# A change to a kernel

A Trainium2 kernel in raw Bass. Each change is traced through the code before it is run; then its result is given, and at the end why.

## The inputs

From the reference program:

~~~python
D_MODEL = 1024
BATCH = 1
SEQ = 512
DEPTH = 1
F32 = jnp.float32
CHUNK = 64
N_BRANCH = 4
BRANCH_WIDTH = D_MODEL
EPS = 1e-6
SSM_HEAD_DIM = 64
SSM_HEADS = BRANCH_WIDTH // SSM_HEAD_DIM
SSM_GROUPS = 4
SSM_STATE = 128
SSM_CONV = 4
SSM_XBC = BRANCH_WIDTH + 2 * SSM_GROUPS * SSM_STATE
LRU_BLOCKS = 16
LRU_BLOCK = BRANCH_WIDTH // LRU_BLOCKS
LRU_CONV = 4
LRU_C = 8.0
RET_HEADS = 8
RET_QK_DIM = 64
RET_V_DIM = BRANCH_WIDTH // RET_HEADS
RET_QK = RET_HEADS * RET_QK_DIM
ROPE_BASE = 10000.0
RWKV_HEAD = 64
RWKV_HEADS = BRANCH_WIDTH // RWKV_HEAD
RWKV_W_LORA = 64
RWKV_A_LORA = 64
RWKV_G_LORA = 128
RWKV_IN = 3 * BRANCH_WIDTH + RWKV_W_LORA + RWKV_A_LORA + RWKV_G_LORA
RWKV_LN_EPS = 64e-5
D_FF = 256 * ((8 * D_MODEL // 3 + 255) // 256)
FFN_CONV = 3
IN_SPLITS = (BRANCH_WIDTH, SSM_XBC, SSM_HEADS,
             BRANCH_WIDTH, BRANCH_WIDTH,
             RET_QK, RET_QK, BRANCH_WIDTH, BRANCH_WIDTH,
             RWKV_IN,
             N_BRANCH * D_MODEL)
def setup_inputs(seed=0):
    out = dict(first_inputs(seed))
    for name, value in second_inputs(seed + 1).items():
        if name != "x":
            out[name + "_2"] = value
    return out
def setup_inputs(seed=0):
    import zlib
    import numpy as np
    out = dict(_drawn_inputs(seed))
    spreads = {}
    factors = {'mix_norm_2': 8.0,
     'w_in_2': 5.684,
     'a_cmp_pos_k_2': 8.0,
     'a_cmp_w1_k_2': 8.0,
     'a_cmp_w2_k_2': 8.0,
     'a_cmp_pos_v_2': 8.0,
     'a_cmp_w1_v_2': 8.0,
     'a_cmp_w2_v_2': 8.0,
     'b_sinks_2': 64.0,
     'c_q_norm_2': 8.0,
     'c_w_q_up_2': 8.0,
     'c_kv_norm_2': 8.0,
     'c_w_kv_up_2': 8.0,
     'w_branch_gate_2': 8.0,
     'w_branch_a_2': 7.421,
     'w_branch_b_2': 8.0,
     'w_branch_c_2': 8.0,
     'w_out_2': 5.061,
     'ffn_norm_2': 52.82,
     'ple_norm_2': 64.0,
     'w_ple_gate_2': 39.464,
     'p_2': 8.0,
     'w_ple_proj_2': 8.0}
    for name, (base, spread) in spreads.items():
        noise = np.random.default_rng([zlib.crc32(name.encode()), seed]).standard_normal(out[name].shape)
        drawn = base * np.exp(spread * noise) if base else spread * noise
        out[name] = __import__('jax').numpy.asarray(drawn.astype(out[name].dtype))
    for name, factor in factors.items():
        out[name] = (out[name] * factor).astype(out[name].dtype)
    return out
~~~

## The kernel

This version passes the check below. Parts that the changes do not touch are left out, as marked.

~~~python
from contextlib import ExitStack
import numpy as np
import concourse.bass as bass
from concourse import mybir
F32 = mybir.dt.float32
F32R = mybir.dt.float32r
BF16 = mybir.dt.bfloat16
I32 = mybir.dt.int32
ALU = mybir.AluOpType
ACT = mybir.ActivationFunctionType
AXX = mybir.AxisListType.X
MUL, ADD, SUB, MAXOP, MINOP = ALU.mult, ALU.add, ALU.subtract, ALU.max, ALU.min
S = 512
# ... lines 14 to 16 left out
NSPL = 3
# ... lines 18 to 106 left out
OWN = ("own",)
# ... lines 108 to 119 left out
    def up(self, name, *key, by=1):
        s = self.semaphore(name)
        self.count[name] += by
        if key:
            self.here(name, *key)
        return s, by
# ... lines 126 to 128 left out
    def due(self, e, *keys):
        need = {}
        for k in keys:
            if k is OWN:
                name, v = e, self.count[e]
            elif k is None or self.known is None:
                continue
            else:
                name, v = k[0], self.known[k]
            if v > self.passed[e].get(name, 0):
                need[name] = max(v, need.get(name, 0))
        self.passed[e].update(need)
        return [(self.semaphore(n), v) for n, v in need.items()]
class Ring:
    def __init__(self, slots, known, after=()):
        self.slots, self.after = slots, list(after)
        self.known = known
        self.n, self.held = 0, set()
        self.at, self.before, self.freed = {}, {}, {}
# ... lines 148 to 160 left out
    def of(self, *key):
        return self.slots[self.at.get(key, 0) if self.known is None else self.known[0][key]]
# ... lines 163 to 167 left out
    def free(self, key, *done):
        assert key not in self.freed, key
        self.freed[key] = done
class Weights:
# ... lines 172 to 196 left out
    def ahead(self, e, key):
        last = min(len(self.plan), (self.place[key] if key else -1) + NSPL + 1)
# ... lines 199 to 257 left out
def build(nc, T, known=None):
    with ExitStack() as ctx:
        D = Done(nc, ctx, known and known["done"])
        up, due, here = D.up, D.due, D.here
        rings = {}
        def ring(name, slots, after=()):
# ... lines 264 to 267 left out
        TT, TS, STT = nc.vector.tensor_tensor, nc.vector.tensor_scalar, nc.vector.scalar_tensor_tensor
        VCP, REC, RED = nc.vector.tensor_copy, nc.vector.reciprocal, nc.vector.tensor_reduce
        SCAN, VSET = nc.vector.tensor_tensor_scan, nc.vector.memset
        GTT, GTS, GCP = nc.gpsimd.tensor_tensor, nc.gpsimd.tensor_scalar, nc.gpsimd.tensor_copy
        ACTV = nc.scalar.activation
        MM, TR = nc.tensor.matmul, nc.tensor.transpose
# ... lines 274 to 279 left out
        def bc(ap, n):
            return ap.unsqueeze(2).to_broadcast([ap.shape[0], ap.shape[1], n])
        def bmid(ap, n):
            return ap.unsqueeze(1).to_broadcast([ap.shape[0], n, ap.shape[1]])
        def r3(ap, n):
            return ap.rearrange("p (a b) -> p a b", b=n)
        def pairs(c, name, n):
            return list(zip(tiles(sb(c, name + "h", n * S, dt=F32R)), tiles(sb(c, name + "l", n * S, dt=F32R))))
        PS = ring("ps", [ctx.enter_context(nc.psum_tensor("ps%d" % i, [128, S], F32))[:, :] for i in range(7)])
        PL = ctx.enter_context(nc.psum_tensor("psl", [128, S], F32))[:, :]
        PT, CT, DP, X = sb(ctx, "PT", NPAR), sb(ctx, "CT", NCON), sb(ctx, "DP", 68), sb(ctx, "X", 8 * S)
# ... lines 291 to 307 left out
        with ExitStack() as c1:
            with ExitStack() as c3:
                U = pairs(c3, "u", 8)
# ... lines 311 to 341 left out
        with ExitStack() as c1:
            XS, BC, DT, ACF = sb(c1, "XS", 8 * S), sb(c1, "BC", 8 * S), sb(c1, "DT", S, 16), sb(c1, "AC", S)
            AC, TK = ACF[0:16, :], sb(c1, "TK", 5 * 64)
# ... lines 345 to 347 left out
            with ExitStack() as c4:
                MMt, XD, XE = tiles(sb(c4, "MM", 4 * S)), sb(c4, "XD", 1024), sb(c4, "XE", 1024)
# ... lines 350 to 353 left out
            dtT, acT, lastb, dte, ea = (r3(TK[:, 64 * i:64 * i + 64], 16) for i in range(5))
# ... lines 355 to 503 left out
        def tensor_program(pe):
# ... lines 505 to 616 left out
            def prep(c, blk):
# ... lines 618 to 634 left out
                b3 = r3(bank("bt", c, blk), 128)
# ... lines 636 to 638 left out
                b3 = r3(bank("vt", c, blk), 128)
# ... lines 640 to 642 left out
                b3 = r3(bank("x", c, blk, 0)[:, 0:256], 64)
# ... lines 644 to 650 left out
                for l in range(1, 6):
                    b3 = r3(bank("p", c, blk, l)[:, 0:256], 64)
# ... lines 653 to 658 left out
                    b3 = r3(bank("x", c, blk, l)[:, 0:256], 64)
# ... lines 660 to 664 left out
                    if l < 5:
                        b3 = r3(bank("y", c, blk, l)[:, 0:256], 64)
# ... lines 667 to 670 left out
            def seq(c):
# ... lines 672 to 674 left out
                b3 = r3(bank("R", c), 64)
# ... lines 676 to 686 left out
                b3 = r3(bank("U", c), 64)
# ... lines 688 to 694 left out
                if c < 7:
                    b3 = r3(bank("S", c), 64)
# ... lines 697 to 701 left out
                b3 = r3(bank("O", c), 64)
# ... lines 703 to 1162 left out
            def mla(l):
# ... lines 1164 to 1178 left out
                def side(name, step):
                    if name[0] == "out":
                        out_side(name, step)
                    elif step < 4:
                        hi, lo = W.views(wv)
                        b, cs = bank(st, "v", step), slice(128 * step, 128 * step + 128)
# ... lines 1185 to 1232 left out
        def scalar_program(act):
            def load(dst, name, src, *key):
                act.dma_start(dst, src).then_inc(*up(name, "ld", *key, by=16))
            def split_hi(n):
                for need in due("act", ("wr%d" % (n % NRAW), n), ("pe", "w", n - NSPL) if n >= NSPL else None):
                    act.wait_ge(*need)
                ACTV(W.pair_of(n)[0], W.raw_of(n), ACT.Copy).then_inc(*up("act", "whi", n))
# ... lines 1240 to 1247 left out
            def rw():
# ... lines 1249 to 1251 left out
                ACTV(DP[0:16, 53:54], P("ssm_a_log")[0:16], ACT.Exp).then_inc(*up("act", "alog"))
# ... lines 1253 to 1255 left out
                for j in range(8):
                    for need in due("act", ("x%d" % (j // 2), "ld")):
                        act.wait_ge(*need)
                    ACTV(U[j][0], Xt[j], ACT.Identity, bias=ZERO, scale=ha["w"](j)).then_inc(*up("act", "hi", "ha", j))
# ... lines 1260 to 1272 left out
                evac(("ss", "ha", 0), km, ACT.Sqrt, ("rt", "ha"), scale=1.0 / 1024, bias=EPSC)
                def shift(i, mu, out):
                    for need in due("act", ("pe", "rw", i), ("dve", "rr", i) if i < EARLY else None):
                        act.wait_ge(*need)
                    ACTV(out, PS.of("rw", i), ACT.Identity, bias=ZERO,
                         scale=DP[:, mu:mu + 1]).then_inc(*up("act", "sh", i))
# ... lines 1279 to 1286 left out
                def square_kk(j):
                    for need in due("act", ("dve", "sh", 2 + j), ("pe", "kk", j - 2) if j >= 2 else None):
                        act.wait_ge(*need)
                    ACTV((rec, Lc)[j % 2], Xt[j], ACT.Square, scale=P("rwkv_k_k", j)).then_inc(*up("act", "kk", j))
                for j in range(8):
# ... lines 1292 to 1295 left out
                    ACTV(Ha[j][0], Yt[4 + j % 3], ACT.Copy).then_inc(*up("act", "hi", "hb", j))
# ... lines 1297 to 1306 left out
                ACTV(BSR[0:16, :], Pp[0:16, :], ACT.Copy).then_inc(*up("act", "rnh"))
                def first_kr(j):
                    for need in due("act", ("dve", "kn", j)):
                        act.wait_ge(*need)
                    ACTV(KR5[:, j, :, 0, 0], r3(rec, 64)[:, :, 0], ACT.Copy).then_inc(*up("act", "kr", j))
                for j in range(8):
# ... lines 1313 to 1320 left out
                    evac(("bw", j), rec, ACT.Sigmoid, ("w", j), bias=P("rwkv_w0", j))
                    evac(("ba", j), at_, ACT.Sigmoid, ("a", j), bias=P("rwkv_a0", j))
                    for need in due("act", OWN):
                        act.wait_ge(*need)
                    ACTV(km, at_, ACT.Identity, bias=DP[:, 42 + j:43 + j],
                         scale=P("rwkv_k_a", j)).then_inc(*up("act", "ka", j))
# ... lines 1327 to 1330 left out
                    ACTV(Pp, Lc, ACT.Exp, scale=-KAPPA).then_inc(*up("act", "pp", j))
                    for need in due("act", OWN):
                        act.wait_ge(*need)
                    ACTV(PC3[:, j, :], r3(Pp, 64)[:, :, 63], ACT.Copy).then_inc(*up("act", "pc", j))
                    ACTV(Pi, Lc, ACT.Exp, scale=KAPPA).then_inc(*up("act", "pi", j))
# ... lines 1336 to 1339 left out
            def prep(c, blk):
                cols, js = slice(256 * blk, 256 * blk + 256), slice(4 * blk, 4 * blk + 4)
                BT, UV = BTs[c % 2], UVs[c % 2]
                if c == 0 and blk == 1:
                    for need in due("act", ("pe", "rk", 7)):
                        act.wait_ge(*need)
                    ACTV(BSR[0:16, :], PL[0:16, :], ACT.Copy).then_inc(*up("act", "bsh"))
# ... lines 1347 to 1349 left out
                for i, lo, sl in halves:
                    key, bl = ("gram", c, blk, i), slice(64 - lo, 128 - lo)
                    for need in due("act", ("dve", "gt", c, blk, i)):
                        act.wait_ge(*need)
                    ACTV(r3(NC_[:, cols], 64)[sl, :, :], r3(PS.of(*key), 128)[bl, :, 0:64],
                         ACT.Copy).then_inc(*up("act", "nc", c, blk, i))
# ... lines 1356 to 1358 left out
                ACTV(BT[:, js, :], r3(PS.of("bt", c, blk), 128), ACT.Copy).then_inc(*up("act", "bt", c, blk))
                PS.free(("bt", c, blk), ("act", "bt", c, blk))
                b3, th = r3(PS.of("vt", c, blk), 128), slice(64 * (c % 2), 64 * (c % 2) + 64)
                for need in due("act", ("pe", "vt", c, blk)):
                    act.wait_ge(*need)
                for i, lo, sl in halves:
                    ACTV(UV[sl, js, i, :], b3[th, :, lo:lo + 64], ACT.Copy).then_inc(*up("act", "vt", c, blk, i))
# ... lines 1366 to 1368 left out
                for l in range(1, 6):
                    for need in due("act", ("pe", "p", c, blk, l)):
                        act.wait_ge(*need)
                    ACTV(P1[:, cols], PS.of("p", c, blk, l)[:, 0:256], ACT.Copy).then_inc(*up("act", "p1", c, blk, l))
# ... lines 1373 to 1375 left out
            def seq(c):
                evac(("R", c), RS, ACT.Copy, ("rs", c))
                yield
                b3 = r3(PS.of("U", c), 64)
                for need in due("act", ("pe", "U", c)):
                    act.wait_ge(*need)
                for i, lo, sl in halves:
                    ul = slice(64 - lo, 128 - lo)
                    ACTV(UVs[c % 2][ul, :, i, :], b3[ul, :, :], ACT.Copy, scale=-1.0).then_inc(*up("act", "uv", c, i))
# ... lines 1385 to 1388 left out
                ACTV(o3[:, :, c * 64:(c + 1) * 64], r3(PS.of("O", c), 64), ACT.Copy).then_inc(*up("act", "o", c))
                PS.free(("O", c), ("act", "o", c))
            def post():
# ... lines 1392 to 1394 left out
                def hn_hi(j):
                    for need in due("act", ("dve", "sc", "hn", j)):
                        act.wait_ge(*need)
                    ACTV(H[j][0], rtmp[j % 4], ACT.Copy).then_inc(*up("act", "hi", "hn", j))
# ... lines 1399 to 1406 left out
                ACTV(sqt[0][0:16, :], PL[0:16, :], ACT.Sqrt, bias=LNEPS[0:16], scale=1.0 / 64).then_inc(*up("act", "vr"))
# ... lines 1408 to 1411 left out
                ACTV(BSR[0:16, :], sqt[0][0:16, :], ACT.Copy).then_inc(*up("act", "vrh"))
                here("act", "end", "po")
            def merge(m, before):
# ... lines 1415 to 1424 left out
                for j in range(8):
                    for need in due("act", ("dve", *result(m, j))):
                        act.wait_ge(*need)
                    if m:
                        ACTV(yp[j][0], Yt[j], ACT.Copy).then_inc(*up("act", "hi", st, j))
                    else:
                        ACTV(yp[j][0], Yt[j], ACT.Identity, bias=ZERO,
                             scale=P("ssm_norm", j)).then_inc(*up("act", "hi", st, j))
# ... lines 1433 to 1440 left out
                if m == 0:
# ... lines 1442 to 1452 left out
                    evac(("ss", "mn", 0), MR, ACT.Sqrt, ("rt", "mn"), scale=1.0 / 1024, bias=EPSC)
                for j in range(8):
# ... lines 1455 to 1460 left out
                    if m == 2:
                        for need in due("act", ("dve", "mt", st, j)):
                            act.wait_ge(*need)
                        ACTV(mp[j][0], Mt[j], ACT.Copy).then_inc(*up("act", "hi", "wo", j))
                here("act", "end", st)
            def softplus(x, tmp4, tag):
# ... lines 1467 to 1470 left out
                ACTV(e, e, ACT.Exp, scale=-1.0).then_inc(*up("act", "spe", tag))
                for need in due("act", ("dve", "spu", tag)):
                    act.wait_ge(*need)
                ACTV(l, u, ACT.Ln).then_inc(*up("act", "spl", tag))
            def mamba():
                hi("dt", 0)
                for need in due("act", *ends("m3")):
                    act.wait_ge(*need)
                for need in due("act", ("pe", "dt", 0)):
                    act.wait_ge(*need)
                ACTV(DT, PS.of("dt", 0)[0:16, :], ACT.Identity,
                     bias=P("ssm_dt_bias")[0:16]).then_inc(*up("act", "dt"))
                PS.free(("dt", 0), ("act", "dt"))
                for need in due("act", OWN):
                    act.wait_ge(*need)
                softplus(DT, sp4, "dt")
                for j in range(16):
                    out = xt[j] if j < 8 else bct[j - 8]
                    hi("mam", j)
                    for need in due("act", ("pe", "mam", j)):
                        act.wait_ge(*need)
                    ACTV(out, PS.of("mam", j), ACT.Identity, bias=P("ssm_conv_b", j),
                         scale=P("ssm_conv_w", 48 + j)).then_inc(*up("act", "cv", "mam", j))
                    for need in due("act", ("dve", "cv", "mam", j)):
                        act.wait_ge(*need)
                    ACTV(out, out, ACT.Silu).then_inc(*up("act", "xbc", j))
                for j in range(8):
                    hi("mam", 16 + j)
                    evac(("mam", 16 + j), Yt[j], ACT.Silu, ("zs", j))
# ... lines 1500 to 1509 stand in the diff
                    if c:
                        for need in due("act", ("dve", "hs", c - 1, 1)):
                            act.wait_ge(*need)
                    ACTV(CD, lastb[:, c, :], ACT.Exp).then_inc(*up("act", "cd", c))
                    if c == 0:
                        for need in due("act", ("dve", "dtT", 1)):
                            act.wait_ge(*need)
                        ACTV(ea, acT, ACT.Exp).then_inc(*up("act", "ea"))
                    for need in due("act", ("pe", "xd", c, 1)):
                        act.wait_ge(*need)
                    for j in range(8):
                        ins = ACTV(xs3[:, j, 128 * c:128 * c + 128], xs3[:, j, 128 * c:128 * c + 128], ACT.Copy,
                                   scale=P("ssm_d", j))
                    ins.then_inc(*up("act", "dx", c))
                here("act", "end", "ms")
            def lru():
                for need in due("act", *ends("m0")):
                    act.wait_ge(*need)
                def gates(j):
                    evac(("lbd", j, 0), ra[j], ACT.Sigmoid, ("ra", j), bias=P("lru_b_a", j))
                    evac(("lbd", j, 1), iu[j], ACT.Sigmoid, ("iu", j), bias=P("lru_b_i", j))
                for j in range(8):
                    hi("lx", j)
                    if j:
                        gates(j - 1)
                    for need in due("act", ("pe", "lx", j)):
                        act.wait_ge(*need)
                    ACTV(xc[j], PS.of("lx", j), ACT.Identity, bias=P("lru_conv_b", j),
                         scale=P("lru_conv_w", 24 + j)).then_inc(*up("act", "cv", "lx", j))
# ... lines 1539 to 1545 left out
                for j in range(8):
                    for need in due("act", ("act", "ra", j)):
                        act.wait_ge(*need)
                    ACTV(lt[j], ra[j], ACT.Tanh, scale=LP[:, 8 + j:9 + j]).then_inc(*up("act", "lt", j))
                    for need in due("act", OWN):
                        act.wait_ge(*need)
                    ACTV(ra[j], ra[j], ACT.Exp, scale=LP[:, j:j + 1]).then_inc(*up("act", "la", j))
# ... lines 1553 to 1567 left out
            def ret():
# ... lines 1569 to 1571 left out
                for j in range(8):
# ... lines 1573 to 1575 left out
                    evac(("rqk", j), rtm[j % 2], ACT.Copy, ("rqk", j))
                for g in range(2):
                    for kg in range(4):
                        hi("rv%d" % g, "w", kg)
                    for c in range(4):
                        evac(("rv%d" % g, c), RV[:, c, 512 * g:512 * g + 512], ACT.Copy, ("rv%d" % g, c))
                for h in range(8):
# ... lines 1583 to 1585 left out
                    ACTV(Yt[h], PS.of("ry", h), ACT.Copy).then_inc(*up("act", "ry", h))
                    PS.free(("ry", h), ("act", "ry", h))
                here("act", "end", "rs")
                for j in range(8):
                    hi("rg", j)
                    evac(("rg", j), RG[j], ACT.Silu, ("rg", j))
                    if j == 0:
                        for need in due("act", ("pe", "rsq", 7), ("dve", "vr1")):
                            act.wait_ge(*need)
                        ACTV(VRr[0:16, :], PL[0:16, :], ACT.Sqrt, bias=EPSC[0:16], scale=1.0 / 128).then_inc(*up("act", "rvr"))
                    if j == 1:
                        for need in due("act", ("dve", "rvr")):
                            act.wait_ge(*need)
                        ACTV(VR2[0:16, :], VRr[0:16, :], ACT.Copy).then_inc(*up("act", "rvh"))
                here("act", "end", "rt")
            def into(nm, j, x):
# ... lines 1602 to 1604 left out
                if tag == "z0":
                    ACTV(sq[2 + j % 2], Xt[j], ACT.Square, scale=P("norm_final", j)).then_inc(*up("act", "sq2", tag, j))
                ACTV(sq[j % 2], Xt[j], ACT.Square).then_inc(*up("act", "sq", tag, j))
                if nm["w"]:
                    ACTV(nm["outs"][j][0], Xt[j], ACT.Identity, bias=ZERO, scale=nm["w"](j)).then_inc(*up("act", "hi", tag, j))
            def total(nm):
                tag = nm["tag"]
                if tag == "z0":
# ... lines 1613 to 1615 left out
                    evac(("ss", tag, 0), RF, ACT.Sqrt, ("rf",), scale=1.0 / 1024, bias=EPSC)
                else:
                    evac(("ss", tag, 0), RR, ACT.Sqrt, ("rt", tag), scale=1.0 / 1024, bias=EPSC)
# ... lines 1619 to 1629 left out
            def ffn(st, dst, here_nm, nm, beside):
                for half in range(2):
                    for i in range(22):
# ... lines 1633 to 1640 left out
                        if st == "ff":
# ... lines 1642 to 1649 left out
                            ACTV(s, PS.of(*key), ACT.Identity, bias=P("ffn_conv_b", c),
                                 scale=P("ffn_conv_w", 88 + c)).then_inc(*up("act", "cv", *key))
# ... lines 1652 to 1666 left out
            def half_hi(st, half, dst, k, q):
# ... lines 1668 to 1670 left out
                ACTV(dst[k][0], s, ACT.Copy).then_inc(*up("act", "hi", (st, half), k))
            def rope_tables():
                for _ in range(2):
                    yield
                for i in range(2):
# ... lines 1676 to 1684 left out
                    ACTV(cos, ang[2], ACT.Sin, scale=-1.0, bias=HP).then_inc(*up("act", "cos", i))
            def compress(l):
                def block(n):
                    for need in due("act", ("dve", "kbs", l, n)):
                        act.wait_ge(*need)
                    ACTV(KBp[0], KBx[l], ACT.Copy).then_inc(*up("act", "kb", l, n))
                block(0)
                yield
                for n in range(2):
# ... lines 1694 to 1701 left out
                    evac(("kct", l, n), HD, ACT.Copy, ("hd", l, n), cols=128)
# ... lines 1703 to 1706 left out
            def z_proj(l, before):
# ... lines 1708 to 1714 left out
                for j in range(18):
# ... lines 1716 to 1718 left out
                    if j not in PLAIN:
                        for need in due("act", ("dve", "rope", st, j - 2) if j - 2 in ROPED else None):
                            act.wait_ge(*need)
                        evac((st, j), tmp2[j % 2], ACT.Copy, ("cp", st, j), scale=0.125 if 5 <= j < 13 else 1.0)
# ... lines 1723 to 1728 left out
                for kg in range(4):
# ... lines 1730 to 1734 left out
                    if kg == 1:
                        for need in due("act", ("pe", "nr", l), ("dve", "rt", l)):
                            act.wait_ge(*need)
                        ACTV(r3(RTC, 16)[:, :, 1:3], r3(PS.of("nr", l)[:, 0:8], 2), ACT.Sqrt, bias=EPSC,
                             scale=1.0 / 256).then_inc(*up("act", "nr", l))
                        PS.free(("nr", l), ("act", "nr", l))
                for c in range(4):
# ... lines 1742 to 1745 left out
                    ACTV(VG[:, c, 0:128], b[:, 256:384], ACT.Identity, bias=ZERO, scale=r)
                    ACTV(VG[:, c, 128:152], b[:, 384:408], ACT.Sigmoid, scale=r).then_inc(*up("act", "zt", l, c))
                    PS.free((st + "t", c), ("dve", "vt", l, c))
                hi(st + "t", "w", 3)
                ACTV(TDUM[1], ZERO, ACT.Exp)
                here("act", "end", st)
            def attend(l, jobs, side):
                for what, *x in attention_steps(jobs):
                    if what == "first":
# ... lines 1755 to 1759 left out
                        ins = ACTV(job["pb"][i % len(job["pb"])][:, 0:nk], b[:, 0:nk], ACT.Exp, bias=s[:, h:h + 1],
# ... lines 1761 to 1763 left out
                        if job["extra"] and h == 7:
                            for need in due("act", ("dve", "sx", *job["key"])):
                                act.wait_ge(*need)
                            ACTV(s[:, 16:24], s[:, 16:24], ACT.Exp).then_inc(*up("act", "ex", *job["key"]))
                    elif what == "second" and x[2] % 2 == 0:
# ... lines 1769 to 1772 left out
                        ACTV(job["pt"][i % 3][:, 0:nk], PS.of("pt", *key)[:, 0:nk],
                             ACT.Copy).then_inc(*up("act", "pc", *key))
# ... lines 1775 to 1777 left out
            def out_side(name, step):
                if step == 2:
# ... lines 1780 to 1782 left out
                    for i, dst in enumerate(out_rows(name)):
                        ins = ACTV(dst[:, 128 * qb:128 * qb + 128], b[:, 128 * i:128 * i + 128], ACT.Copy)
                    ins.then_inc(*up("act", "out", *name))
                    PS.free(("ot", *name), ("act", "out", *name))
            def latent_hi(tag, k, out, x):
                ACTV(out[0], x, ACT.Copy).then_inc(*up("act", "hi", tag, k))
            def nsa(l):
                for need in due("act", ("dve", "rope", "z%d" % l, 13), ("dve", "kcm", l, 1)):
                    act.wait_ge(*need)
                def side(name, step):
                    kind, _, qb = name[:3]
                    if kind == "cmp" and step == 1:
                        for need in due("act", ("dve", "cx", l, qb)):
                            act.wait_ge(*need)
                        ACTV(cmA[qb % 2], cmA[qb % 2], ACT.Exp).then_inc(*up("act", "cx", l, qb))
                    elif kind == "cmp" and step == 3:
                        for need in due("act", ("pe", "c2", l, qb)):
                            act.wait_ge(*need)
                        ACTV(cmA[qb % 2], PS.of("c2", l, qb)[:, 0:256], ACT.Copy).then_inc(*up("act", "cmt", l, qb))
# ... lines 1802 to 1810 left out
            def mla(l):
                st = "la%d" % l
                ZC = ZCx[l]
                def both(key, dst, j, scale):
                    for need in due("act", ("pe", *key)):
                        act.wait_ge(*need)
                    ACTV(dst[2 * j][0:64, :], PS.of(*key)[0:64, :], ACT.Copy, scale=scale)
                    ACTV(dst[2 * j + 1][64:128, :], PS.of(*key)[64:128, :], ACT.Copy,
                         scale=scale).then_inc(*up("act", "up", *key))
# ... lines 1820 to 1827 left out
                for i, rs in enumerate((slice(64, 96), slice(0, 32))):
                    load(x4[rs, :, i, :], "kpe%d" % i, bmid(kpe[rs, :], 4), l)
                for j in (4, 5):
                    evac((st, "q", j), tmp2[j % 2], ACT.Copy, ("cp", st, j), scale=SC)
# ... lines 1832 to 1847 left out
            def branches(l):
# ... lines 1849 to 1851 left out
                for k, x in enumerate(Yx[l] + OCx[l]):
                    ACTV(op[k][0], x, ACT.Copy).then_inc(*up("act", "hi", st, k))
                for j in range(8):
                    for m in range(3):
                        n = 3 * j + m
                        hi(st, "g", j, m)
                        if j and m == 1:
                            for need in due("act", ("dve", "mt", st, 3 * j - 1)):
                                act.wait_ge(*need)
                            ACTV(mp2x[l][j - 1][0], Mx[l][j - 1], ACT.Copy).then_inc(*up("act", "hi", "mp%d" % l, j - 1))
# ... lines 1862 to 1866 left out
            def out_proj(l):
                for need in due("act", ("dve", "mt", "br%d" % l, 23)):
                    act.wait_ge(*need)
                ACTV(mp2x[l][7][0], Mx[l][7], ACT.Copy).then_inc(*up("act", "hi", "mp%d" % l, 7))
                residual("wo%d" % l, LN["ff%d" % l])
            def ple(l):
# ... lines 1873 to 1876 left out
                for k in range(2):
                    ACTV(act2[k][0], PLE[:, k * S:k * S + S], ACT.Copy).then_inc(*up("act", "hi", "ple%d" % l, k))
# ... lines 1879 to 1917 left out
        def vector_program(dve):
            def weight_lo(n):
# ... lines 1920 to 1922 left out
                TT(l, W.raw_of(n), h.bitcast(F32), SUB).then_inc(*up("dve", "wlo", n))
# ... lines 1924 to 1926 left out
            def split_lo(src, pair, hi_key, key):
                for need in due("dve", hi_key):
                    dve.wait_ge(*need)
                TT(pair[1], src, pair[0].bitcast(F32), SUB).then_inc(*up(*key))
# ... lines 1931 to 1937 left out
            def softplus(dst, x, tmp4, tag):
# ... lines 1939 to 1941 left out
                TS(u, e, 1.0, None, ADD).then_inc(*up("dve", "spu", tag))
                for need in due("dve", OWN):
                    dve.wait_ge(*need)
                TS(d, u, -1.0, 1e-30, ADD, MAXOP).then_inc(*up("dve"))
# ... lines 1946 to 1954 left out
                TS(u, u, 1.0, None, ALU.is_equal).then_inc(*up("dve"))
# ... lines 1956 to 1982 left out
            def rw():
# ... lines 1984 to 1990 left out
                TS(DP[:, 0:26], PT[:, PCOL["rwkv_mu"]:PCOL["rwkv_mu"] + 26], -1.0, 1.0, MUL, ADD)
                TS(DP[:, 26:42], PT[:, PCOL["rwkv_w0"]:PCOL["rwkv_w0"] + 16], -1.0, None, MUL)
                TS(DP[:, 42:50], PT[:, PCOL["rwkv_k_a"]:PCOL["rwkv_k_a"] + 8], -1.0, 1.0, MUL, ADD)
                for need in due("dve", ("act", "alog")):
                    dve.wait_ge(*need)
                TS(DP[0:16, 53:54], DP[0:16, 53:54], -1.0, None, MUL).then_inc(*up("dve", "dp"))
                first, ha = iter(W.ahead("dve", None)), LN["ha"]
                for j in range(8):
                    for need in due("dve", ("act", "hi", "ha", j)):
                        dve.wait_ge(*need)
                    STT(U[j][1], Xt[j], ha["w"](j), U[j][0].bitcast(F32), MUL, SUB).then_inc(*up("dve", "lo", "ha", j))
# ... lines 2002 to 2009 left out
                VCP(r3(H2R[0:16, :], 64), bc(C("ident")[0:16, 0:16], 64))
                VCP(r3(H2R[32:48, :], 64), bc(C("ident")[0:16, 0:16], 64)).then_inc(*up("dve", "h2"))
# ... lines 2012 to 2038 left out
                for j in range(8):
# ... lines 2040 to 2042 left out
                    if j == 5:
                        for need in due("dve", ("pe", "hrt")):
                            dve.wait_ge(*need)
                        VCP(DP[:, 62:66], r3(PS.of("hrt")[:, 0:64], 16)[:, :, 0]).then_inc(*up("dve", "hrt"))
# ... lines 2047 to 2055 left out
                TS(Pp[0:16, :], Pp[0:16, :], 1e-12, None, MAXOP).then_inc(*up("dve"))
# ... lines 2057 to 2061 left out
                TT(BSR[32:48, :], Pp[0:16, :], BSF[0:16, :], SUB).then_inc(*up("dve", "rn"))
# ... lines 2063 to 2097 left out
            def prep(c, blk):
                u = c % 2
                cols, js = slice(256 * blk, 256 * blk + 256), slice(4 * blk, 4 * blk + 4)
# ... lines 2101 to 2104 left out
                for i, l_, sl in halves:
                    bl = slice(64 - l_, 128 - l_)
# ... lines 2107 to 2113 left out
                if c == 0 and blk == 1:
                    for need in due("dve", ("act", "bsh")):
                        dve.wait_ge(*need)
                    TT(BSR[32:48, :], PL[0:16, :], BSF[0:16, :], SUB).then_inc(*up("dve", "bs"))
# ... lines 2118 to 2121 left out
                TT(xi3, bmid(C("x0"), 4), nl3, SUB).then_inc(*up("dve", "xi", c, blk, 0))
                for need in due("dve", ("pe", "x", c, blk, 0), ("pe", "p", c - 1, blk, 5) if c else None):
                    dve.wait_ge(*need)
                TT(xj3, bmid(C("x0"), 4), r3(PS.of("x", c, blk, 0)[:, 0:256], 64),
                   SUB).then_inc(*up("dve", "xj", c, blk, 0))
                PS.free(("x", c, blk, 0), ("dve", "xj", c, blk, 0))
                yield
                for l in range(1, 6):
                    yield
                    if l < 5:
                        for need in due("dve", ("pe", "y", c, blk, l), ("dve", "xj", c, blk, l - 1)):
                            dve.wait_ge(*need)
                        TT(Xjb, Xjb, PS.of("y", c, blk, l)[:, 0:256], SUB).then_inc(*up("dve", "xj", c, blk, l))
# ... lines 2135 to 2137 left out
                    TT(Xib, Xib, PS.of("x", c, blk, l)[:, 0:256], SUB).then_inc(*up("dve", "xi", c, blk, l))
                    PS.free(("x", c, blk, l), ("dve", "xi", c, blk, l))
                    yield
            def seq(c):
                yield
                yield
                if c < 7:
# ... lines 2145 to 2150 left out
                    else:
                        VCP(STn, PS.of("S", c)).then_inc(*up("dve", "stn", c))
# ... lines 2153 to 2155 left out
                    TT(r3(ST, 64), r3(STn, 64), bc(PC3[:, :, c], 64), MUL).then_inc(*up("dve", "st", c))
                if c == 0:
                    lo("rw", 25)
            def post():
# ... lines 2160 to 2192 left out
                TT(BSR[32:48, :], sqt[0][0:16, :], BSF[0:16, :], SUB).then_inc(*up("dve", "vr"))
# ... lines 2194 to 2212 left out
            def result_lo(m, j):
# ... lines 2214 to 2216 left out
                else:
                    for need in due("dve", ("act", "hi", "m0", j)):
                        dve.wait_ge(*need)
                    STT(yp[j][1], Yt[j], P("ssm_norm", j), yp[j][0].bitcast(F32), MUL, SUB).then_inc(*up(*key))
# ... lines 2221 to 2261 left out
            def mamba():
# ... lines 2263 to 2269 left out
                TS(sp4[0], DT, DP[0:16, 53:54], None, MUL).then_inc(*up("dve"))
                for need in due("dve", OWN):
                    dve.wait_ge(*need)
                for c in range(4):
                    cs = slice(128 * c, 128 * c + 128)
                    SCAN(AC[:, cs], C("ones")[0:16, :], sp4[0][:, cs], 0.0, MUL, ADD).then_inc(*up("dve", "ac", c))
                for j in range(16):
                    lo("mam", j)
                    conv(("mam", j), PS.of("mam", j), xt[j] if j < 8 else bct[j - 8], "ssm_conv_w", 16, j, 4)
                for j in range(8):
                    lo("mam", 16 + j)
                    for i, dst in enumerate((dtT, acT) if j == 0 else ()):
                        for need in due("dve", ("pe", "dtT", i)):
                            dve.wait_ge(*need)
                        VCP(dst, r3(PS.of("dtT", i)[:, 0:64], 16)).then_inc(*up("dve", "dtT", i))
                        PS.free(("dtT", i), ("dve", "dtT", i))
                here("dve", "end", "mb")
                for need in due("dve", ("dve", "dtT", 1)):
                    dve.wait_ge(*need)
                for c in range(4):
                    cs = slice(128 * c, 128 * c + 128)
                    for hf in range(2):
                        for need in due("dve", ("pe", "xd", c, hf)):
                            dve.wait_ge(*need)
                        TT(r3(XD[:, 512 * hf:512 * hf + 512], 64), r3(PS.of("xd", c, hf), 64),
                           bc(dtT[:, c, 8 * hf:8 * hf + 8], 64), MUL).then_inc(*up("dve", "xd", c, hf))
                        PS.free(("xd", c, hf), ("dve", "xd", c, hf))
                    for need in due("dve", ("pe", "cb", c)):
                        dve.wait_ge(*need)
                    TT(r3(CB, 128), r3(PS.of("cb", c), 128), bmid(C("causal01"), 4), MUL).then_inc(*up("dve", "cb", c))
                    PS.free(("cb", c), ("dve", "cb", c))
                    def decayed(g):
                        for need in due("dve", ("act", "seg", c, g), ("dve", "cb", c)):
                            dve.wait_ge(*need)
                        TT(r3(MMt[g], 128), r3(MMt[g], 128), bmid(CB[:, 128 * g:128 * g + 128], 4),
                           MUL).then_inc(*up("dve", "M", c, g))
                    for g in range(4):
# ... lines 2307 to 2318 stand in the diff
                    for need in due("dve", OWN):
                        dve.wait_ge(*need)
                    TT(dte[:, c, :], lastb[:, c, :], acT[:, c, :], SUB).then_inc(*up("dve", "dte", c))
                    for need in due("dve", ("act", "dte", c)):
                        dve.wait_ge(*need)
                    TT(r3(XE, 64), r3(XD, 64), bc(dte[:, c, :], 64), MUL).then_inc(*up("dve", "xe", c))
                    for hf in range(2):
                        hs = slice(512 * hf, 512 * hf + 512)
                        if c:
                            s = mtmp[hf]
                            for need in due("dve", ("pe", "yo", c, hf), ("act", "ea")):
                                dve.wait_ge(*need)
                            TT(r3(s, 64), r3(PS.of("yo", c, hf), 64), bc(ea[:, c, 8 * hf:8 * hf + 8], 64),
                               MUL).then_inc(*up("dve", "yo", c, hf))
                            PS.free(("yo", c, hf), ("dve", "yo", c, hf))
                            for need in due("dve", OWN, ("pe", "yd", c, hf)):
                                dve.wait_ge(*need)
                            TT(YK[:, hs], PS.of("yd", c, hf), s, ADD).then_inc(*up("dve", "yk", c, hf))
                        else:
                            for need in due("dve", ("pe", "yd", c, hf)):
                                dve.wait_ge(*need)
                            VCP(YK[:, hs], PS.of("yd", c, hf)).then_inc(*up("dve", "yk", c, hf))
                        PS.free(("yd", c, hf), ("dve", "yk", c, hf))
                    if c < 3:
                        for hf in range(2):
                            hs = slice(512 * hf, 512 * hf + 512)
                            for need in due("dve", ("pe", "hs", c, hf)):
                                dve.wait_ge(*need)
                            if c:
                                for need in due("dve", ("act", "cd", c)):
                                    dve.wait_ge(*need)
                                TT(r3(HS[:, hs], 64), r3(HS[:, hs], 64), bc(CD[:, 8 * hf:8 * hf + 8], 64),
# ... lines 2351 to 2353 left out
                                TT(HS[:, hs], HS[:, hs], PS.of("hs", c, hf), ADD).then_inc(*up("dve", "hs", c, hf))
                            else:
                                VCP(HS[:, hs], PS.of("hs", c, hf)).then_inc(*up("dve", "hs", c, hf))
                            PS.free(("hs", c, hf), ("dve", "hs", c, hf))
# ... lines 2358 to 2369 left out
            def lru():
# ... lines 2371 to 2376 left out
                for j in range(8):
# ... lines 2378 to 2382 left out
                    if j == 3:
                        TS(LP[:, 0:8], PT[:, PCOL["lru_lam"]:PCOL["lru_lam"] + 8], -1.0, None, MUL).then_inc(*up("dve", "lam"))
# ... lines 2385 to 2387 left out
                        TS(LP[:, 0:8], LP[:, 8:16], -8.0, None, MUL).then_inc(*up("dve"))
                        for need in due("dve", OWN):
                            dve.wait_ge(*need)
                        TS(LP[:, 8:16], LP[:, 8:16], 8.0, None, MUL).then_inc(*up("dve", "lp"))
                gated(7)
                for j in range(8):
# ... lines 2394 to 2401 left out
                    TS(lt[j], lt[j], 2.0 ** -116, None, MAXOP).then_inc(*up("dve", "lt", j))
# ... lines 2403 to 2420 left out
            def ret():
# ... lines 2422 to 2427 left out
                for r in (0, 32):
                    ins = VCP(RSEL[r:r + 16, :], C("ident")[0:16, 0:16])
# ... lines 2430 to 2432 left out
                def turn(j):
                    rope("rqk", j, ("rsw", j), [(slice(0, 128), RG[j])], Dc[8], Dc[9], rtm, ("act", "rqk", j))
# ... lines 2435 to 2439 left out
                def centre(g, c):
# ... lines 2441 to 2446 left out
                    TS(m, m, -1.0 / 128, None, MUL).then_inc(*up("dve"))
                    for need in due("dve", OWN):
                        dve.wait_ge(*need)
                    TT(v, v, bc(m, 128), ADD).then_inc(*up("dve", "rv%d" % g, c))
# ... lines 2451 to 2476 left out
                for j in range(8):
# ... lines 2478 to 2482 left out
                    if j == 1:
                        for need in due("dve", ("act", "rvh")):
                            dve.wait_ge(*need)
                        TT(VR2[32:48, :], VRr[0:16, :], VR2.bitcast(F32)[0:16, :], SUB).then_inc(*up("dve", "rvl"))
# ... lines 2487 to 2491 left out
            def tally(nm, j):
# ... lines 2493 to 2500 left out
                if nm["w"]:
# ... lines 2502 to 2504 left out
                    STT(lo_, Xt[j], nm["w"](j), hi.bitcast(F32), MUL, SUB).then_inc(*up("dve", "lo", tag, j))
            def root(nm):
                tag = nm["tag"]
                if tag == "z0":
                    for need in due("dve", ("pe", "ss", tag, 0)):
                        dve.wait_ge(*need)
                    TS(RR, PS.of("ss", tag, 0), EPS / 1024, EPS * EPS, MUL, ADD).then_inc(*up("dve"))
# ... lines 2512 to 2600 left out
            def rope_tables():
                TS(DP[:, 54:62], PT[:, PCOL["norm_final"]:PCOL["norm_final"] + 8], 1.0, None, MUL).then_inc(*up("dve"))
# ... lines 2603 to 2607 left out
                VCP(posf, posi).then_inc(*up("dve", "pos"))
# ... lines 2609 to 2612 left out
                TS(SINKN, PS.of("sink")[:, 0:16], -1.0, None, MUL).then_inc(*up("dve", "sinkn"))
                PS.free(("sink",), ("dve", "sinkn"))
                VSET(HP, float(np.pi / 2))
                VCP(identB, C("ident"))
                VCP(mask2, C("mB")).then_inc(*up("dve"))
# ... lines 2618 to 2620 left out
                for i in range(2):
                    for need in due("dve", ("pe", "pos"), ("act", "cos", 0) if i else None):
                        dve.wait_ge(*need)
                    TS(a, PS.of("pos"), C("invf", 2 * i, 2 * i + 1), None, MUL).then_inc(*up("dve", "pa", i))
# ... lines 2625 to 2627 left out
                    TS(n, a, float(1 / (2 * np.pi)), 12582912.0, MUL, ADD).then_inc(*up("dve"))
# ... lines 2629 to 2631 left out
                    TS(n, n, -12582912.0, None, ADD).then_inc(*up("dve"))
# ... lines 2633 to 2640 left out
                    TS(a, a, 3.1415925, -3.1415925, MINOP, MAXOP).then_inc(*up("dve", "ang", i))
# ... lines 2642 to 2646 left out
                    TS(sin, sin, C("invf", 2 * i + 1, 2 * i + 2), None, MUL).then_inc(*up("dve", "sin", i))
# ... lines 2648 to 2686 left out
            def z_proj(l, before):
# ... lines 2688 to 2732 left out
                VCP(RTC, PS.of("rt", l)[:, 0:64]).then_inc(*up("dve", "rt", l))
# ... lines 2734 to 2764 left out
            def attend(l, jobs, side):
                for what, *x in attention_steps(jobs):
                    if what == "first":
# ... lines 2768 to 2774 left out
                        if x:
                            for need in due("dve", OWN):
                                dve.wait_ge(*need)
                            TT(s[:, h:h + 1], s[:, h:h + 1], SINKN[:, 8 * l + h:8 * l + h + 1],
                               MINOP).then_inc(*up("dve", "mx", *key))
                        if x and h == 7:
                            for need in due("dve", OWN):
                                dve.wait_ge(*need)
                            TT(s[:, 16:24], s[:, 0:8], SINKN[:, 8 * l:8 * l + 8], SUB).then_inc(*up("dve", "sx", *job["key"]))
                    elif what == "second" and x[2] % 2:
# ... lines 2785 to 2788 left out
                        VCP(job["pt"][i % 3][:, 0:nk], PS.of("pt", *key)[:, 0:nk]).then_inc(*up("dve", "pc", *key))
                        PS.free(("pt", *key), ("dve", "pc", *key))
                    elif what == "end":
# ... lines 2792 to 2803 left out
                        if key[0] in ("f0", "f1"):
# ... lines 2805 to 2809 left out
                            TT(r3(tmp2[1] if n else oab[0], 64), ob3, bc(s[:, 8:16], 64), MUL).then_inc(*up("dve", "ob", *key))
# ... lines 2811 to 2814 left out
                        else:
# ... lines 2816 to 2820 left out
                            TT(r3(out_buffer(name), 64), ob3, bc(s[:, 8:16], 64), MUL).then_inc(*up("dve", "o", *name))
# ... lines 2822 to 2826 left out
            def nsa(l):
                def side(name, step):
# ... lines 2829 to 2836 left out
                    if step == 1:
# ... lines 2838 to 2850 left out
                        TT(c3d, c3d, bc(s[:, 0:8], 32), ADD).then_inc(*up("dve", "cx", l, qb))
# ... lines 2852 to 2976 left out
        def gpsimd_program(pool):
            def third_lo(tag, srcs, outs):
                for j in range(2, len(outs), 3):
                    for need in due("pool", ("act", "hi", tag, j)):
                        pool.wait_ge(*need)
                    GTT(outs[j][1], srcs[j % len(srcs)], outs[j][0].bitcast(F32), SUB).then_inc(*up(*lo_key(tag, j)))
# ... lines 2983 to 3117 left out
    up = [t for j in range(22) for t in (22 + j, j)]
# ... lines 3119 to 3173 left out
~~~

## The check

Each version is built for the chip and then run in the instruction-level simulator with its race detector on. The run must end, and the outputs must be finite and agree with the reference within bounds. A version can fail by a data race, a semaphore race, a deadlock, NaN or inf, wrong values, a read of memory that it has not written, or a refusal by the build. The simulator fills memory that was never written with NaN and refuses most reads of bytes that still belong to an earlier tile. The race detector takes semaphore waits and drains, with what follows from them, as order. Queue order serves between TensorE's matmuls and transposes, except in the row-tile case below; on another engine it does not order a compute instruction's write after an earlier compute instruction's read, whatever the distance. It also counts as data races, when nothing orders them, two engines on one PSUM bank and 32-partition quadrant, reads included; two matmuls from different row tiles of one tiling mode into one bank and quadrant; and two Pool instructions in which different Q7 cores both read or both write the same 16 partitions, the cores being counted from each operand's start partition. A wait on an engine's compute instruction covers its earlier compute instructions. Most reads of SBUF or PSUM bytes last written under another tensor's name are refused, padding included.

## Change 1, to the kernel above

~~~diff
--- before.py
+++ after.py
@@ -1500,10 +1500,22 @@
                 here("act", "end", "mb")
                 for c in range(4):
                     evac(("btk", c), BTK, ACT.Copy, ("btk", c))
-                    for g in range(4):
+                    for g in (0, 2):
+                        for need in due("act", ("pe", "seg", c, g + 1), ("dve", "dtT", 1),
+                                        ("pe", "yd", c - 1, g // 2) if c else None):
+                            act.wait_ge(*need)
+                        for h in range(4):
+                            hs = slice(128 * h, 128 * h + 128)
+                            n = 4 * (g + 1) + h
+                            ins = ACTV(MMt[g + 1][:, hs], PS.of("seg", c, g + 1)[:, hs], ACT.Relu, scale=-1.0,
+                                       bias=acT[:, c, n:n + 1])
+                        ins.then_inc(*up("act", "sub", c, g + 1))
                         for need in due("act", ("dve", "seg", c, g)):
                             act.wait_ge(*need)
                         ACTV(MMt[g], MMt[g], ACT.Exp).then_inc(*up("act", "seg", c, g))
+                        for need in due("act", OWN):
+                            act.wait_ge(*need)
+                        ACTV(MMt[g + 1], MMt[g + 1], ACT.Exp, scale=-1.0).then_inc(*up("act", "seg", c, g + 1))
                     for need in due("act", ("dve", "dte", c)):
                         act.wait_ge(*need)
                     ACTV(dte[:, c, :], dte[:, c, :], ACT.Exp).then_inc(*up("act", "dte", c))
@@ -2307,12 +2319,15 @@
                         b3, M = r3(PS.of("seg", c, g), 128), MMt[g]
                         for need in due("dve", ("pe", "seg", c, g), ("pe", "yd", c - 1, g // 2) if c else None):
                             dve.wait_ge(*need)
-                        VCP(lastb[:, c, 4 * g:4 * g + 4], b3[:, :, 127]).then_inc(*up("dve"))
-                        TT(r3(M, 128), b3, bc(acT[:, c, 4 * g:4 * g + 4], 128), SUB).then_inc(*up("dve", "sub", c, g))
-                        PS.free(("seg", c, g), ("dve", "sub", c, g))
-                        for need in due("dve", OWN):
-                            dve.wait_ge(*need)
-                        TS(M, M, 0.0, None, MINOP).then_inc(*up("dve", "seg", c, g))
+                        VCP(lastb[:, c, 4 * g:4 * g + 4], b3[:, :, 127]).then_inc(*up("dve", "last", c, g))
+                        if g % 2:
+                            PS.free(("seg", c, g), ("dve", "last", c, g), ("act", "sub", c, g))
+                        else:
+                            TT(r3(M, 128), b3, bc(acT[:, c, 4 * g:4 * g + 4], 128), SUB).then_inc(*up("dve", "sub", c, g))
+                            PS.free(("seg", c, g), ("dve", "sub", c, g))
+                            for need in due("dve", OWN):
+                                dve.wait_ge(*need)
+                            TS(M, M, 0.0, None, MINOP).then_inc(*up("dve", "seg", c, g))
                         if g:
                             decayed(g - 1)
                     decayed(3)
~~~

### Trace

1. The diff, hunk by hunk.
- Hunk 1, ScalarE `mamba()`: the loop over `g` becomes `for g in (0, 2)`. For the odd group `g + 1` four `ACT.Relu` activations read PSUM bank `("seg", c, g + 1)` in 128-column slices, take `acT[:, c, n:n + 1]` as bias and write `MMt[g + 1]`. The new key is `("act", "sub", c, g + 1)`. An `OWN` wait and `Exp` with `scale=-1.0` follow, under `("act", "seg", c, g + 1)`.
- Hunk 2, VectorE `mamba()`: the `lastb` copy gets the key `("dve", "last", c, g)`. For odd `g` the `SUB`, the `OWN` wait and the `MINOP` go, and the bank is freed on `("dve", "last", c, g)` and `("act", "sub", c, g)`. Even `g` is as before.

2. Arithmetic. The old code forms exp(min(b − a, 0)), with b the bank value and a the `acT` column. The new code forms Relu(−b + a) = max(a − b, 0), then exp(−max(a − b, 0)) = exp(min(b − a, 0)). The two agree. The Exp argument is at most 0, so no overflow arises from finite b and a.

3. Indices. `acT` is `r3(TK[:, 64:128], 16)`, shape [128, 4, 16]. For g = 0, `n = 4 * 1 + h` runs 4..7; for g = 2, `n = 4 * 3 + h` runs 12..15. The old slices `4 * g:4 * g + 4` for g = 1 and 3 were 4:8 and 12:16, head h paired with columns 128h..128h+127. They match, and `hs` ends at 512, the width of bank and tile.

4. Operand legality. ScalarE may read PSUM; the output is fp32 SBUF; the bias is a [128, 1] fp32 SBUF pointer operand. The Trainium skill, "ScalarE: Activation LUTs", states that bias may be a per-partition pointer and that relu is in every table set. No allocation is added.

5. Who writes `acT` before the new read? VectorE: `VCP(dst, r3(PS.of("dtT", i)[:, 0:64], 16)).then_inc(*up("dve", "dtT", i))`, with i = 1 for `acT`. The new wait list holds `("dve", "dtT", 1)`, which orders the read after that write.

6. Write-after-read on `MMt[1]` and `MMt[3]`. At c ≥ 1 ScalarE waits on `("pe", "yd", c - 1, g // 2)`: index 0 for g = 0, index 1 for g = 2. The old writer for groups 1 and 3 waited on 1 // 2 = 0 and 3 // 2 = 1, the same keys. The `yd` matmul lines are left out, so the link from `decayed` of chunk c − 1 through TensorE is not printed. At c = 0 the order against earlier users of that storage also lies in omitted lines; ScalarE has passed `("dve", "dtT", 1)` by then.

7. Same-engine order on ScalarE. The Relu writes `MMt[g + 1]`, the Exp reads and rewrites it. `due("act", OWN)` takes `self.count["act"]`, which includes both `("act", "sub", c, g + 1)` and `("act", "seg", c, g)`. A wait on the fourth Relu covers the first three. The read-after-write is closed by that wait. On VectorE, `decayed(g + 1)` waits on `("act", "seg", c, g + 1)`, which the new Exp raises.

8. Removed waits and keys. For odd `g` the `OWN` wait is gone and `("dve", "seg", c, g)` and `("dve", "sub", c, g)` are no longer raised. ScalarE now asks for `("dve", "seg", c, g)` with g in (0, 2) only. `lastb` is read by `TT(dte[:, c, :], lastb[:, c, :], ...)` behind `due("dve", OWN)`, and by `ACTV(CD, lastb[:, c, :], ...)` behind `("dve", "dte", c)`. Both come after the g = 3 copy.

9. Can the waits form a cycle? Chunk 0: ScalarE needs `("pe", "seg", 0, 1)`, then `("dve", "seg", 0, 0)`, which needs only bank (0, 0). VectorE then copies from (0, 1), runs `decayed(0)` on `("act", "seg", 0, 0)`, handles g = 2, runs `decayed(1)` on `("act", "seg", 0, 1)`. ScalarE raises both without needing bank (0, 3). Next ScalarE needs `("pe", "seg", 0, 3)` before `("act", "seg", 0, 2)`; VectorE waits for the same bank before `decayed(2)`. Frees of odd banks now need `("act", "sub", c, g)`, which depends only on TensorE keys that the old reader also needed, on the `btk` evacuation and on earlier ScalarE work. The TensorE order is left out; the printed lines show no cycle.

10. The odd bank now has two readers. Is one ordered after the other? For c = 0, g = 1:
- VectorE waits on `("pe", "seg", 0, 1)` only, then runs `VCP(lastb[:, 0, 4:8], b3[:, :, 127])`, reading columns 127, 255, 383, 511 of that bank on all 128 partitions.
- ScalarE waits on `("pe", "seg", 0, 1)` and `("dve", "dtT", 1)`, then four Relus read columns 0..511 of the same bank on all 128 partitions.

11. ScalarE after VectorE? No wait names `("dve", "last", 0, 1)`; the key is used only in `PS.free`. The VectorE keys ScalarE has passed, up to `("dve", "dtT", 1)`, precede the chunk loop. `("dve", "seg", 0, 0)` is awaited after the Relus and counts an instruction before the copy anyway.

12. VectorE after ScalarE? Before the g = 1 copy in chunk 0 VectorE has waited on TensorE keys and `OWN`. Its first ScalarE wait in the loop is `decayed(0)`, written after the copy. A path through TensorE would need `("pe", "seg", 0, 1)` to follow the Relus that read it, which cannot be. The two-key `PS.free` orders the next writer after both readers; it sets no order between them. So two engines read one bank, all four quadrants, unordered. The check counts this as a data race, reads included, and the Trainium skill, "PSUM — Partial Sum Buffer", records a collision error for a ScalarE read beside a VectorE read on one bank and quadrant, even at disjoint columns.

13. Other trips. For g = 3, the Relus come before the wait on `("dve", "seg", c, 2)`. VectorE has passed `("act", "seg", c, 1)` in `decayed(1)`, which precedes the group-3 Relus. Neither side orders the pair. Chunks 1 to 3 add only the `yd` wait, shared by both engines, so all eight odd banks show the same gap through (3, 3). Even banks are read by VectorE alone.

14. Weighing. Values, indices, operands and SBUF orders hold on the printed lines, and no cycle is visible. The unordered ScalarE and VectorE reads of bank `("seg", 0, 1)` are missing an order on every schedule and arise in the first chunk. The forecast is a data race by PSUM bank conflict between the Relu activations and the `lastb` copy.

Verdict before the run: it fails with a data race (chance of passing: 4 in 100).

### Result

The version failed with a data race.

~~~text
PsumBankConflict: PSUM bank conflict (core 0): DVE READ(ps4) and the earlier Activation READ(ps4) both use PSUM bank 4, partitions 0-31, and nothing orders them: the earlier instruction is Activation instruction #470 and engine DVE is only synchronized with Activation instructions through #464.
Prior Instruction I-20876 : ACT Activation out=[dt.float32@MM_65_set+896:[[2048, 128], [1, 128]]] in=[dt.float32@ps4_set+384:[[512, 128], [1, 128]], dt.float32@TK_60_set+71:[[320, 128], [1, 1]], -1, 0] func=ActivationFunctionType.Relu  update:S[s_act_done]++1
Current Instruction I-25949 : DVE TensorCopy wait:S[s_pe_done]>=493 out=[dt.float32@TK_60_set+132:[[320, 128], [1, 4]]] in=[dt.float32@ps4_set+127:[[512, 128], [128, 4]]]  update:S[s_dve_done]++1
~~~

## Trying a fix

Steps 10 to 12 found this fault. Relu #470 reads `ps4_set+384` with bias `TK_60_set+71`, head 7; the `lastb` copy reads `ps4_set+127` into `TK_60_set+132`, so c = 0, g = 1. VectorE knows ScalarE only through #464. The Relus must wait for `("dve", "last", c, g + 1)`, in both odd groups.

~~~diff
--- before.py
+++ after.py
@@ -1502,5 +1502,5 @@
                     evac(("btk", c), BTK, ACT.Copy, ("btk", c))
                     for g in (0, 2):
-                        for need in due("act", ("pe", "seg", c, g + 1), ("dve", "dtT", 1),
+                        for need in due("act", ("pe", "seg", c, g + 1), ("dve", "last", c, g + 1), ("dve", "dtT", 1),
                                         ("pe", "yd", c - 1, g // 2) if c else None):
                             act.wait_ge(*need)
~~~

The wait puts all four Relus after the VectorE copy on every odd bank, and `PS.free` still holds the next writer behind both. The copy for g = 1 precedes `decayed(0)`, and that for g = 3 precedes `decayed(2)`, so neither needs the ScalarE results that the new wait for that same copy delays: no cycle. The remaining risk is a second fault in omitted lines, such as earlier users of the `MMt` storage or ring handling of two free keys; it looks small. Chance of passing: 91 in 100.

The patched version passed the check.

The pass confirms that ordering the Relus after the copy cures the race in the simulator; the patched version was not run on a chip. "The Relus must wait" is too strong: as long as two engines read the bank, one order between the readers is needed, either way. The forecast's "no cycle" also rests on the left-out TensorE order. Given up is the Relus' overlap with VectorE's `SUB` and `MINOP` for the even group, which precede the awaited copy. In the printed lines the other order would put the wait on the VectorE side: for odd `g` the `lastb` copy would wait for `("act", "sub", c, g)`. That version was not run.

## Why change 1 failed

The deciding rule is in the check and in the Trainium skill, "PSUM — Partial Sum Buffer": two engines on one bank and quadrant collide, reads included. Before the change, VectorE alone read each `seg` bank in the printed lines, so no second engine could read it beside the copy or the `SUB`.

On a chip, overlapping reads raise `PSUM_COLLISION` and mostly return wrong data, by that page; this kernel on a chip is not run.

The trace in hindsight. Steps 10 to 12 decided it, and they hold.

One detail of step 9 is false: `("act", "sub", c, g)` does not depend "only" on the things listed there, since the Relus also wait on `("dve", "dtT", 1)`, as step 5 says. VectorE raises that key before its chunk loop, so it adds no cycle in the printed lines. The same step's "needs only bank (0, 0)" holds among the `seg` banks alone: VectorE also passes its `xd` and `cb` waits before it raises `("dve", "seg", 0, 0)`.

Step 6 (the `yd` link and earlier users of `MMt`) and step 9 (TensorE order, no cycle) rested on left-out lines. The patched version keeps the Relu slices, the arithmetic and the two-key frees, and its pass supports steps 2, 3, 6 and 9 in the simulator. Its extra wait also orders the Relus after earlier VectorE work, so step 6 is not tested with the change's own waits alone. The other seven odd banks of step 13 appear in no message; the patch orders them with the same line, and no run tested them apart.

To carry over. When part of a PSUM evacuation moves to another engine, list every remaining reader of that bank, small column copies included, and check that in each 32-partition quadrant of it only one engine reads, or that waits order the two engines, directly or through another engine. A shared wait on the matmul and a free on both keys set no order between the readers.
